# A change to a kernel

A Trainium2 kernel in Tile. Each change is traced through the code before it is run; then its result is given, and at the end why.

## The inputs

From the reference program:

~~~python
D_MODEL = 1024
BATCH = 1
SEQ = 512
DEPTH = 2
SSM_GROUP = 16
N_GROUPS = D_MODEL // SSM_GROUP
SSM_STATE = 64
N_HEADS = 16
HEAD_DIM = D_MODEL // N_HEADS
ATTN_DIM = N_HEADS * HEAD_DIM
D_FF = 4 * D_MODEL
Q_BLOCK = 128
N_A_LAYERS = DEPTH // 2
N_B_LAYERS = DEPTH - N_A_LAYERS
RMS_EPS = 1e-6
DT_MIN = 1e-3
DT_MAX = 1e-1
kernel_name = "s5_fox_yoco_hybrid_trunk"
_drawn_inputs = setup_inputs
def setup_inputs(seed: int = 0) -> dict:
    key = jax.random.key(seed)
    ks = jax.random.split(key, 20)
    f32 = jnp.float32
    def nrm(k, shape, scale):
        return scale * jax.random.normal(k, shape, f32)
    x = nrm(ks[0], (BATCH, SEQ, D_MODEL), 1.0)
    mix_norm = 1.0 + nrm(ks[1], (DEPTH, D_MODEL), 0.05)
    mlp_norm = 1.0 + nrm(ks[2], (DEPTH, D_MODEL), 0.05)
    mlp_w1 = nrm(ks[3], (DEPTH, D_MODEL, D_FF), D_MODEL ** -0.5)
    mlp_w2 = nrm(ks[4], (DEPTH, D_FF, D_MODEL), 0.5 * D_FF ** -0.5)
    ssm_log_dt = jax.random.uniform(ks[5], (N_A_LAYERS, N_GROUPS), f32,
                                    math.log(DT_MIN), math.log(DT_MAX))
    ssm_a_re = -0.5 + nrm(ks[6], (N_A_LAYERS, N_GROUPS, SSM_STATE), 0.01)
    ssm_a_im = math.pi * jnp.arange(SSM_STATE, dtype=f32) + nrm(ks[7], (N_A_LAYERS, N_GROUPS, SSM_STATE), 0.01)
    ssm_b_re = nrm(ks[8], (N_A_LAYERS, N_GROUPS, SSM_STATE, SSM_GROUP), (2 * SSM_GROUP) ** -0.5)
    ssm_b_im = nrm(ks[9], (N_A_LAYERS, N_GROUPS, SSM_STATE, SSM_GROUP), (2 * SSM_GROUP) ** -0.5)
    ssm_c_re = nrm(ks[10], (N_A_LAYERS, N_GROUPS, SSM_GROUP, SSM_STATE), (2 * SSM_STATE) ** -0.5)
    ssm_c_im = nrm(ks[11], (N_A_LAYERS, N_GROUPS, SSM_GROUP, SSM_STATE), (2 * SSM_STATE) ** -0.5)
    ssm_d = nrm(ks[12], (N_A_LAYERS, D_MODEL), 1.0)
    ssm_w_glu = nrm(ks[13], (N_A_LAYERS, D_MODEL, 2 * D_MODEL), D_MODEL ** -0.5)
    kv_norm = 1.0 + nrm(ks[14], (D_MODEL,), 0.05)
    w_kvf = nrm(ks[15], (D_MODEL, 2 * ATTN_DIM + N_HEADS), D_MODEL ** -0.5)
    b_f = jax.random.uniform(ks[16], (N_HEADS,), f32, 0.5, 3.0)
    attn_wq = nrm(ks[17], (N_B_LAYERS, D_MODEL, ATTN_DIM), D_MODEL ** -0.5)
    attn_wo = nrm(ks[18], (N_B_LAYERS, ATTN_DIM, D_MODEL), ATTN_DIM ** -0.5)
    final_norm = 1.0 + nrm(ks[19], (D_MODEL,), 0.05)
    return {"x": x, "mix_norm": mix_norm, "mlp_norm": mlp_norm, "mlp_w1": mlp_w1, "mlp_w2": mlp_w2,
            "ssm_log_dt": ssm_log_dt, "ssm_a_re": ssm_a_re, "ssm_a_im": ssm_a_im,
            "ssm_b_re": ssm_b_re, "ssm_b_im": ssm_b_im, "ssm_c_re": ssm_c_re, "ssm_c_im": ssm_c_im,
            "ssm_d": ssm_d, "ssm_w_glu": ssm_w_glu, "kv_norm": kv_norm, "w_kvf": w_kvf, "b_f": b_f,
            "attn_wq": attn_wq, "attn_wo": attn_wo, "final_norm": final_norm}
def setup_inputs(seed=0):
    import zlib
    import numpy as np
    out = dict(_drawn_inputs(seed))
    spreads = {}
    factors = {'ssm_a_re': 8.0,
     'ssm_b_re': 3.267,
     'ssm_b_im': 3.243,
     'ssm_c_re': 3.226,
     'ssm_c_im': 3.295}
    for name, (base, spread) in spreads.items():
        noise = np.random.default_rng([zlib.crc32(name.encode()), seed]).standard_normal(out[name].shape)
        drawn = base * np.exp(spread * noise) if base else spread * noise
        out[name] = __import__('jax').numpy.asarray(drawn.astype(out[name].dtype))
    for name, factor in factors.items():
        out[name] = (out[name] * factor).astype(out[name].dtype)
    return out
~~~

## The kernel

This version passes the check below. Parts that the changes do not touch are left out, as marked.

~~~python
import math
from contextlib import ExitStack
import concourse.bass as bass
import concourse.tile as tile
from concourse import mybir
from concourse.masks import make_identity
F32 = mybir.dt.float32
F32R = mybir.dt.float32r
I32 = mybir.dt.int32
AF = mybir.ActivationFunctionType
ALU = mybir.AluOpType
AX = mybir.AxisListType
PSUM = bass.MemoryType.PSUM
P = 128
SEQ = 512
D = 1024
KT = D // P
FF = 4096
NG = 64
GC = 16
NS = 64
T = 8
NCH = SEQ // T
GB = 8
NB = NG // GB
NH = 16
HD = 64
EPS = 1e-6
MAGIC = 12582912.0
TWO_PI = 2.0 * math.pi
UPTO = None
def body(tc, x, mix_norm, mlp_norm, mlp_w1, mlp_w2, log_dt, a_re, a_im, b_re, b_im,
         c_re, c_im, ssm_d, w_glu, kv_norm, w_kvf, b_f, wq, wo, final_norm, out):
    nc = tc.nc
    V, S, G, TE, DMA = nc.vector, nc.scalar, nc.gpsimd, nc.tensor, nc.sync
    with ExitStack() as ctx:
        cp = ctx.enter_context(tc.tile_pool(name="cp", bufs=1))
        ap_ = ctx.enter_context(tc.tile_pool(name="ap", bufs=9))
        stp = ctx.enter_context(tc.tile_pool(name="stp", bufs=3))
        wqp = ctx.enter_context(tc.tile_pool(name="wqp", bufs=4))
        ps = ctx.enter_context(tc.tile_pool(name="ps", bufs=8, space=PSUM))
        def act_t(name):
            return ap_.tile([P, 2, SEQ], F32R, name=name, tag="act")
        def pst(name):
            return ps.tile([P, 512], F32, name=name, tag="ps")
        ident = cp.tile([P, P], F32, name="ident")
        make_identity(nc, ident)
        ones = cp.tile([P, P], F32, name="ones")
        G.memset(ones, 1.0)
        gl = cp.tile([4 * KT, P], F32, name="gl")
        def rsqrt_mean(pool, ss, n, shape, tagp):
            a = pool.tile(shape, F32, name=tagp + "a", tag=tagp + "a")
            V.tensor_scalar(a, ss, 1.0 / n, EPS, ALU.mult, ALU.add)
            ah = pool.tile(shape, F32, name=tagp + "ah", tag=tagp + "ah")
            V.tensor_scalar(ah, a, -0.5, None, ALU.mult)
            y = pool.tile(shape, F32, name=tagp + "y", tag=tagp + "y")
            yi = y.bitcast(I32)
            V.tensor_scalar(yi, a.bitcast(I32), 1, None, ALU.logical_shift_right)
            V.tensor_scalar(yi, yi, -1.0, float(0x5F3759DF), ALU.mult, ALU.add)
            u = pool.tile(shape, F32, name=tagp + "u", tag=tagp + "u")
            for _ in range(4):
                V.tensor_tensor(u, y, y, op=ALU.mult)
                V.tensor_tensor(u, u, ah, op=ALU.mult)
                V.scalar_tensor_tensor(y, u, 1.5, y, op0=ALU.add, op1=ALU.mult)
            return y
        with ExitStack() as s5c:
            sp = s5c.enter_context(tc.tile_pool(name="sp", bufs=1))
            bp = s5c.enter_context(tc.tile_pool(name="bp", bufs=2))
            dp = s5c.enter_context(tc.tile_pool(name="dp", bufs=4, space=bass.MemoryType.DRAM))
            ldt = sp.tile([P, NG], F32, name="ldt")
            DMA.dma_start(ldt, log_dt[0].partition_broadcast(P))
            at = bp.tile([NG, 2, 2, NS], F32, name="at", tag="z", bufs=1)
# ... lines 73 to 75 left out
            def load_bc(sw):
                bc = wqp.tile([P, 2048], F32, name="bc", tag="wq")
                bcb = bc[0:64].rearrange("g (h e) -> g h e", h=2)
                bcc = bc[64:128].rearrange("g (c h p) -> g c h p", h=2, p=NS)
                for h in range(2):
                    b, c = ((b_re, c_re), (b_im, c_im))[(h + sw) % 2]
                    DMA.dma_start(bcb[:, h, :], b[0].rearrange("g p c -> g (p c)"))
                    DMA.dma_start(bcc[:, :, h, :], c[0])
                bcs.append((bcb, bcc))
            load_bc(0)
            xth = [wqp.tile([P, T // 2, 512], F32, name="xt", tag="wq") for _ in range(2)]
# ... lines 87 to 91 left out
            gbc = bp.tile([P, D], F32, name="gbc", tag="tB", bufs=2)
            DMA.dma_start(gbc, mix_norm[0].partition_broadcast(P))
            load_bc(1)
            def xt(t):
                return xth[t // 4][:, t % 4, :]
            dg = sp.tile([NG, 2, GC], F32, name="dg")
# ... lines 98 to 101 left out
            sg = sp.tile([P, 6], F32, name="sg")
# ... lines 103 to 108 left out
            V.memset(sg[:, 4:5], MAGIC)
            V.memset(sg[:, 3:4], 0.5 * math.pi)
            S.activation(sg[:, 5:6], sg[:, 0:1], AF.Sin)
            jt = sp.tile([P, T + 1], F32, name="jt")
            for m in range(T + 1):
                G.memset(jt[:, m:m + 1], float(m))
            dup = sp.tile([P, 64], F32, name="dup")
            G.tensor_copy(dup[0:64], ident[0:64, 0:64])
            G.tensor_copy(dup[64:128], ident[64:128, 64:128])
            ti = sp.tile([P, 1], I32, name="ti")
# ... lines 119 to 122 left out
            ab = sp.tile([P, 2, NG], F32, name="ab")
            S.activation(ab, pa[:, 0:128].rearrange("p (h g) -> p h g", h=2), AF.Copy)
            are, aim = ab[:, 0, :], ab[:, 1, :]
            def small(name):
                return sp.tile([P, NG], F32, name=name)
            def exp_acc(dst, src):
                n, r, q = small(dst.name + "n"), small(dst.name + "r"), small(dst.name + "q")
                V.tensor_scalar(n, src, 1.0 / math.log(2.0), MAGIC, ALU.mult, ALU.add)
                V.tensor_scalar(n, n, MAGIC, -126.0, ALU.subtract, ALU.max)
                V.tensor_scalar(n, n, 127.0, None, ALU.min)
                V.scalar_tensor_tensor(r, n, -0.693359375, src, op0=ALU.mult, op1=ALU.add)
                V.scalar_tensor_tensor(r, n, 2.12194440e-4, r, op0=ALU.mult, op1=ALU.add)
                V.tensor_scalar(q, r, 1.0 / 5040.0, None, ALU.mult)
                for f in (720.0, 120.0, 24.0, 6.0, 2.0, 1.0):
                    V.scalar_tensor_tensor(q, q, 1.0 / f, r, op0=ALU.add, op1=ALU.mult)
                V.tensor_scalar(n.bitcast(I32), n, 127.0, 8388608.0, ALU.add, ALU.mult)
                V.scalar_tensor_tensor(dst.t, q, 1.0, n, op0=ALU.add, op1=ALU.mult)
            class Dst:
                def __init__(self, name):
                    self.name, self.t = name, small(name)
            def bcast(ap, n):
                return ap.unsqueeze(2).broadcast_to([P, NG, n])
            def brow(ap):
                return ap.unsqueeze(1).broadcast_to([P, NG, ap.shape[-1]])
            def reduce(a, k):
                V.tensor_scalar(k, a, MAGIC, MAGIC, ALU.add, ALU.subtract)
                V.tensor_tensor(a, a, k, op=ALU.subtract)
            dt_ = Dst("dtt")
            exp_acc(dt_, ldt)
            dtt = dt_.t
            ard, th = small("ard"), small("th")
            V.tensor_tensor(th, aim, dtt, op=ALU.mult)
            G.tensor_tensor(ard, are, dtt, op=ALU.mult)
# ... lines 156 to 162 left out
            tmp = [bp.tile([P, 2, NG, T], F32, name="tmp", tag=tg, bufs=nb)
# ... lines 164 to 174 left out
            tA = [sp.tile([P, NG, T], F32, name=f"tA{i}") for i in range(2)]
            rr = Dst("rr")
            exp_acc(rr, ard)
            V.reciprocal(RN[:, :, 0], rr.t)
            G.tensor_copy(RP[:, :, 0], rr.t)
# ... lines 180 to 183 left out
            tk = bp.tile([P, NG, T], F32, name="tk", tag="P2", bufs=2)
            for i, f in ((0, f8), (1, f64)):
                G.tensor_tensor(tA[i], bcast(f, T), brow(jt[:, 0:T]), op=ALU.mult)
                G.tensor_scalar(tk, tA[i], MAGIC, MAGIC, ALU.add, ALU.subtract)
                G.tensor_tensor(tA[i], tA[i], tk, op=ALU.subtract)
            r8 = small("r8")
            G.tensor_copy(r8, RP[:, :, T - 1])
            den, cr, ci, t1 = small("den"), small("cr"), small("ci"), small("t1")
            wr, wi, t2 = small("wr"), small("wi"), small("t2")
# ... lines 193 to 196 left out
            V.tensor_tensor(wr, rr.t, CM[:, :, 0], op=ALU.mult)
            V.tensor_scalar(wr, wr, 1.0, None, ALU.subtract)
            V.tensor_tensor(wi, rr.t, SM[:, :, 0], op=ALU.mult)
# ... lines 200 to 207 left out
            ML = sp.tile([P, 4, NG, T], F32, name="ML")
# ... lines 209 to 214 left out
            V.tensor_tensor(M2, MI, bcast(cr, T), op=ALU.mult)
            V.tensor_tensor(kk, MR, bcast(ci, T), op=ALU.mult)
            V.tensor_tensor(M2, M2, kk, op=ALU.add)
            V.tensor_scalar(M2, M2, sg[:, 0:1], None, ALU.mult)
            V.scalar_tensor_tensor(L1, RP, sg[:, 1:2], CM, op0=ALU.mult, op1=ALU.mult)
            V.scalar_tensor_tensor(L2, RP, -1.0, SM, op0=ALU.mult, op1=ALU.mult)
            XY = sp.tile([P, 4, NG, GC], F32, name="XY")
            gview = gbc.rearrange("p (g c) -> p g c", c=GC)
            for sw in range(2):
                for half in range(2):
                    px = pst("px")
                    for c8 in range(8):
                        c = half * 8 + c8
                        src = bcs[sw][0].rearrange("g h (p c) -> g (h p) c", c=GC)[:, :, c]
                        TE.transpose(px[:, c8 * 64:(c8 + 1) * 64], src, ident[0:64, 0:64])
                    V.tensor_tensor(XY[:, sw, :, half * 8:half * 8 + 8].rearrange("p g c -> p c g"),
                                    px.rearrange("p (c g) -> p c g", g=NG),
                                    gview[:, :, half * 8:half * 8 + 8].rearrange("p g c -> p c g"),
                                    op=ALU.mult)
                for half in range(2):
                    px = pst("px")
                    for c8 in range(8):
                        c = half * 8 + c8
                        TE.transpose(px[:, c8 * 64:(c8 + 1) * 64], bcs[sw][1][:, c], ident[64:128, 64:128])
                    S.activation(XY[:, 2 + sw, :, half * 8:half * 8 + 8].rearrange("p g c -> p c g"),
                                 px.rearrange("p (c g) -> p c g", g=NG), AF.Copy)
            W = {}
            def bm(m, b):
                return m[:, b * GB:(b + 1) * GB, :].unsqueeze(2).broadcast_to([P, GB, GC, T])
            def bx(n, b):
                return XY[:, n, b * GB:(b + 1) * GB, :].unsqueeze(3).broadcast_to([P, GB, GC, T])
            SRC = {"Win": (M1, M2, 0), "Wout": (L1, L2, 2)}
            def a_mul(nm_, b, part):
                m1, m2_, n = SRC[nm_]
                if part == 0:
                    if nm_ == "Win":
                        W[nm_, b] = bp.tile([P, GB, GC, T], F32, name="Win", tag="Win", bufs=3)
                    else:
                        W["TW", b] = wqp.tile([P, 2, GB, GC, T], F32, name="TW", tag="wq")
                        W[nm_, b] = W["TW", b][:, 0]
                    V.tensor_tensor(W[nm_, b], bm(m1, b), bx(n, b), op=ALU.mult)
                else:
                    W["tB", nm_] = bp.tile([P, GB, GC, T], F32, name="tB", tag="tB", bufs=2)
                    V.tensor_tensor(W["tB", nm_], bm(m2_, b), bx(n + 1, b), op=ALU.mult)
            def a_add(nm_, b):
                G.tensor_tensor(W[nm_, b], W[nm_, b], W["tB", nm_], op=ALU.add)
            CS = {}
            def fl(ap):
                return ap.rearrange("p g j -> p (g j)")
            def tables(q):
                gs = slice(q * GB, (q + 1) * GB)
                cs_t = ap_.tile([P, 2, GB, NCH], F32, name="cs", tag="act")
                CS[q] = cs_t
                an = bp.tile([P, GB, T, T], F32, name="an", tag="an", bufs=1)
                kn = bp.tile([P, GB, T, T], F32, name="kn", tag="kn", bufs=1)
                G.tensor_tensor(an, tA[1][:, gs, :].unsqueeze(3).broadcast_to([P, GB, T, T]),
                                tA[0][:, gs, :].unsqueeze(2).broadcast_to([P, GB, T, T]), op=ALU.add)
                af, kf = an.rearrange("p g a b -> p (g a b)"), kn.rearrange("p g a b -> p (g a b)")
                S.activation(kf, af, AF.Identity, bias=sg[:, 4:5])
                V.scalar_tensor_tensor(af, kf, MAGIC, af, op0=ALU.subtract, op1=ALU.subtract)
                S.activation(fl(cs_t[:, 1]), af, AF.Sin, scale=sg[:, 2:3])
                S.activation(kf, af, AF.Abs)
                S.activation(fl(cs_t[:, 0]), kf, AF.Sin, scale=-TWO_PI, bias=sg[:, 3:4])
            with tc.high_priority():
                ss = sp.tile([P, T], F32, name="ss")
                junk = bp.tile([P, 512], F32, name="junk", tag="P3", bufs=2)
                for t in range(T):
                    S.activation(junk, xt(t), AF.Square, accum_out=ss[:, t:t + 1])
                pn = pst("pn")
                for h in range(2):
                    TE.matmul(pn[h * 64:(h + 1) * 64, 0:T], dup, ss, start=True, stop=True)
                rx = rsqrt_mean(sp, pn[:, 0:T], float(D), [P, T], "rx")
                xsh = [ap_.tile([P, GB, GC, T], F32, name="xs", tag="act") for _ in range(4)]
                for q in range(4):
                    for t in range(T):
                        src = xt(t)[:, q * P:q * P + P].rearrange("p (g c) -> p g c", c=GC)
                        if t % 2:
                            S.activation(xsh[q][:, :, :, t], src, AF.Copy, scale=rx[:, t:t + 1])
                        else:
                            G.tensor_scalar(xsh[q][:, :, :, t], src, rx[:, t:t + 1], None, ALU.mult)
            tf = sp.tile([P, 1], F32, name="tf")
            V.tensor_scalar(ti, ti, T - 1, None, ALU.bitwise_and)
            V.tensor_copy(tf, ti)
            mask = sp.tile([P, GC, T], F32, name="mask")
            V.tensor_scalar(mask, jt[:, 0:T].unsqueeze(1).broadcast_to([P, GC, T]), tf, None, ALU.is_ge)
            drep = sp.tile([NG, GC, T], F32, name="drep")
# ... lines 301 to 306 left out
            Uall = sp.tile([P, NG, NCH], F32, name="Uall")
            def make_u(b):
                hs = slice((b // 4) * 64, (b // 4) * 64 + 64)
                pu = pst("pu")
                for g in range(GB):
                    TE.transpose(pu[:, g * 64:(g + 1) * 64], xsh[b % 4][hs, g], ident[hs, hs])
                S.activation(Uall[:, b * GB:(b + 1) * GB, :], pu.rearrange("p (g j) -> p g j", g=GB), AF.Copy)
            def g2(name, bufs=1):
                return bp.tile([P, GB, NCH], F32, name=name, tag=name, bufs=bufs)
            WT, TP, DD, DS, DEC, PP, YU, YZ = {}, {}, {}, {}, {}, {}, {}, {}
            Z = []
            def b_pw(b):
                WT[b] = bp.tile([P, GB, P], F32, name="WinT", tag="WinT", bufs=2)
                for hf in range(2):
                    pw = pst("pw")
                    for g4 in range(4):
                        TE.transpose(pw[:, g4 * P:(g4 + 1) * P], W["Win", b][:, hf * 4 + g4], ident)
                    S.activation(WT[b][:, hf * 4:hf * 4 + 4, :], pw.rearrange("p (g c) -> p g c", g=4), AF.Copy)
            def b_pt(b):
                TP[b] = [pst("pt") for _ in range(2)]
                for g in range(GB):
                    TE.matmul(TP[b][g // 4][:, (g % 4) * P:(g % 4 + 1) * P], W["Win", b][:, g], W["Wout", b][:, g],
                              start=True, stop=True)
            def b_toep(b):
                Toep = W["TW", b][:, 1].rearrange("p g c t -> p g (c t)")
                for hf in range(2):
                    V.tensor_tensor(Toep[:, hf * 4:hf * 4 + 4, :], TP[b][hf].rearrange("p (g c) -> p g c", g=4),
                                    mask.rearrange("p c t -> p (c t)").unsqueeze(1).broadcast_to([P, 4, P]),
                                    op=ALU.mult)
                TP[b] = Toep
            def swap(dst, src):
                DMA.dma_start(dst[0:64], src[64:128])
                DMA.dma_start(dst[64:128], src[0:64])
            def c_dec(b):
                DEC[b] = g2("dec")
                S.activation(DEC[b], r8[:, b * GB:(b + 1) * GB].unsqueeze(2).broadcast_to([P, GB, NCH]), AF.Copy)
                G.memset(DEC[b][:, :, NCH - 1:NCH], 0.0)
            def c_pd(b):
                pd = pst("pd")
                for g in range(GB):
                    TE.matmul(pd[:, g * 64:(g + 1) * 64], WT[b][:, g], Uall[:, b * GB + g, :],
                              start=True, stop=True)
                DD[b], DS[b] = g2("dd", 2), g2("ds", 2)
                S.activation(fl(DD[b]), pd, AF.Copy)
                swap(DS[b], DD[b])
            def c_cos(b):
                G.tensor_tensor(DD[b], DD[b], CS[b][:, 0], op=ALU.mult)
            def c_scan(b):
                V.tensor_tensor(DS[b], DS[b], CS[b][:, 1], op=ALU.mult)
                V.tensor_tensor(DD[b], DD[b], DS[b], op=ALU.add)
                tz = bp.tile([P, GB * NCH + 1], F32, name="tz", tag="tz", bufs=1)
                V.memset(tz[:, 0:1], 0.0)
                V.tensor_tensor_scan(tz[:, 1:GB * NCH + 1], fl(DD[b]), fl(DEC[b]), 0.0, op0=ALU.add, op1=ALU.mult)
                tzs = tz[:, 0:GB * NCH].rearrange("p (g j) -> p g j", g=GB)
                P1, P2, P3 = g2("P1", 2), g2("P2", 2), g2("P3", 2)
                V.tensor_tensor(P2, tzs, CS[b][:, 1], op=ALU.mult)
                swap(P3, P2)
                G.tensor_tensor(P1, tzs, CS[b][:, 0], op=ALU.mult)
                PP[b] = (P1, P3)
            def c_padd(b):
                G.tensor_tensor(PP[b][0], PP[b][0], PP[b][1], op=ALU.add)
            def d_ud(b):
                gs = slice(b * GB, (b + 1) * GB)
                YU[b] = g2("UD", 2)
                G.tensor_tensor(YU[b], Uall[:, gs, :], Dk[:, gs].unsqueeze(2).broadcast_to([P, GB, NCH]),
                                op=ALU.mult)
            def d_py(b):
                py = pst("py")
                for g in range(GB):
                    cs = slice(g * 64, (g + 1) * 64)
                    TE.matmul(py[:, cs], TP[b][:, g], Uall[:, b * GB + g, :], start=True, stop=False)
                    TE.matmul(py[:, cs], W["Wout", b][:, g], PP[b][0][:, g, :], start=False, stop=True)
                YZ[b] = py
            def d_yv(b):
                V.tensor_tensor(YU[b], YZ[b].rearrange("p (g j) -> p g j", g=GB), YU[b], op=ALU.add)
                yz = bp.tile([P, T, NCH], F32, name="yz", tag="yz", bufs=2)
                scr = dp.tile([GB, P, NCH], F32, name="scr", tag="scr")
                DMA.dma_start(scr.rearrange("g q j -> q g j"), YU[b])
                DMA.dma_start(yz, scr.rearrange("g (c t) j -> (g c) t j", t=T))
                YZ[b] = yz
            def e_gelu(b):
                z = bp.tile([P, SEQ], F32, name="z", tag="z", bufs=1)
                S.activation(z.rearrange("p (j t) -> p t j", t=T), YZ[b], AF.Gelu_apprx_tanh)
                zt = act_t("zt")
                Z.append(zt)
                S.activation(zt[:, 0], z, AF.Copy)
                V.tensor_tensor(zt[:, 1], z, zt[:, 0].bitcast(F32), op=ALU.subtract)
            def on(fn, b, *a):
                if 0 <= b < NB:
                    fn(*(a[:1] + (b,) + a[1:]) if a else (b,))
            for b in range(2):
                a_mul("Win", b, 0)
                a_mul("Win", b, 1)
                a_add("Win", b)
                a_mul("Wout", b, 0)
                a_mul("Wout", b, 1)
                a_add("Wout", b)
                if b == 0:
                    make_u(0)
                    b_pw(0)
                    b_pt(0)
                    b_toep(0)
                    c_dec(0)
            make_u(4)
            for b in range(NB):
                tables(b)
                if b not in (0, 4):
                    make_u(b)
            ENG = {mybir.EngineType.PE, mybir.EngineType.DVE, mybir.EngineType.Activation, mybir.EngineType.Pool}
            with tc.manual_schedule(engines=ENG):
                for n in range(NB + 2):
                    on(c_pd, n)
                    on(c_padd, n - 1)
                    on(d_ud, n)
                    on(c_cos, n)
                    on(b_pw, n + 1)
                    on(a_mul, n + 2, "Win", 0)
                    on(a_mul, n + 2, "Win", 1)
                    on(a_add, n + 2, "Win")
                    on(b_pt, n + 1)
                    on(d_py, n - 1)
                    on(a_mul, n + 2, "Wout", 0)
                    on(a_mul, n + 2, "Wout", 1)
                    on(a_add, n + 2, "Wout")
                    on(c_scan, n)
                    on(b_toep, n + 1)
                    on(d_yv, n - 1)
                    on(c_dec, n + 1)
                    on(e_gelu, n - 2)
        pg = pst("pg")
        TE.transpose(pg[:, 0:4 * KT], gl, ident[0:4 * KT, 0:4 * KT])
        gains = cp.tile([P, 4, KT], F32, name="gains")
        V.tensor_copy(gains, pg[:, 0:4 * KT].rearrange("p (i k) -> p i k", i=4))
        def dump(tiles):
            for k in range(KT):
                zz = stp.tile([P, SEQ], F32, name="zz", tag="zz")
                V.tensor_copy(zz, tiles[k])
                DMA.dma_start(out[0].rearrange("t (k p) -> k p t", p=P)[k], zz)
        if UPTO == "z":
            for k in range(KT):
                zz = stp.tile([P, SEQ], F32, name="zz", tag="zz")
# ... lines 448 to 450 left out
        hp = ctx.enter_context(tc.tile_pool(name="hp", bufs=1))
        m2 = ctx.enter_context(tc.tile_pool(name="m2", bufs=2))
        kvp = ctx.enter_context(tc.tile_pool(name="kvp", bufs=1))
        def act2_t(name):
            return m2.tile([P, 2, SEQ], F32R, name=name, tag="act2", bufs=8)
        def tmp_t(name, bufs=4):
            return m2.tile([P, SEQ], F32, name=name, tag="tmp", bufs=bufs)
        def wchunk(w, r0, c0):
            st = stp.tile([P, 4, 256], F32, name="st", tag="st")
            DMA.dma_start(st, w[r0:r0 + 512, c0:c0 + 256].rearrange("(k p) n -> p k n", p=P))
            wt = wqp.tile([P, 2, 4, 256], F32R, name="wt", tag="wq")
            S.activation(wt[:, 0], st, AF.Copy)
            V.tensor_tensor(wt[:, 1], st, wt[:, 0].bitcast(F32), op=ALU.subtract)
            return wt
        PASSES = ((0, 0), (0, 1), (1, 0))
        def gemm_pair(w, r0, c0, acts, pts):
            for _ in gemm_pieces(w, r0, c0, acts, pts):
                pass
        def gemm_pieces(w, r0, c0, acts, pts):
            for kh in range(2):
                wt = wchunk(w, r0 + kh * 512, c0)
                for m in range(2):
                    yield
                    n = 0
                    for k in range(4):
                        for a, b in PASSES:
                            TE.matmul(pts[m], wt[:, a, k, m * P:(m + 1) * P], acts[kh * 4 + k][:, b],
                                      start=(kh == 0 and n == 0), stop=(kh == 1 and n == 11))
                            n += 1
        def split_act(dst, src):
            S.activation(dst[:, 0], src, AF.Copy)
            V.tensor_tensor(dst[:, 1], src, dst[:, 0].bitcast(F32), op=ALU.subtract)
        def split_gain(dst, k, gi):
            g = gains[:, gi, k:k + 1]
            S.activation(dst[:, 0], hT[:, k, :], AF.Copy, scale=g)
            V.scalar_tensor_tensor(dst[:, 1], hT[:, k, :], g, dst[:, 0].bitcast(F32),
                                   op0=ALU.mult, op1=ALU.subtract)
        class Norm:
            def __init__(self):
                self.ss = None
            def add(self, k):
                sq = tmp_t("sq")
                S.activation(sq, hT[:, k, :], AF.Square)
                if self.ss is None:
                    self.ss = m2.tile([P, SEQ], F32, name="ssum", tag="ssum", bufs=1)
                    G.tensor_copy(self.ss, sq)
                else:
                    G.tensor_tensor(self.ss, self.ss, sq, op=ALU.add)
            def finish(self, bc=True):
# ... lines 500 to 511 left out
                rbc = m2.tile([P, SEQ], F32, name="rbc", tag="rbc", bufs=1)
                S.activation(rbc, pb, AF.Copy)
                return rv, rbc
        hT = hp.tile([P, KT, SEQ], F32, name="hT")
        for h in range(2):
            xr = []
            for i in range(2):
                xr.append(m2.tile([P, 2, 512], F32, name="xr", tag="pT", bufs=2))
# ... lines 520 to 526 left out
        H = []
# ... lines 528 to 547 left out
        def mlp(layer, H, rbc, after):
            for q in range(4):
                A = []
# ... lines 551 to 570 left out
        HK, HQ = [], []
        nm = Norm()
        def after0(m):
            nm.add(m)
            h = act2_t("hk")
            split_gain(h, m, 1)
            HK.append(h)
# ... lines 578 to 586 left out
        wf = m2.tile([P, KT, NH], F32, name="wf", tag="tmp", bufs=4)
        DMA.dma_start(wf, w_kvf[:, 2 * D:2 * D + NH].rearrange("(k p) n -> p k n", p=P))
        wfp = wqp.tile([P, 2, KT, P], F32R, name="wfp", tag="wq")
# ... lines 590 to 594 left out
        bft = m2.tile([P, 1], F32, name="bft", bufs=1)
# ... lines 596 to 605 left out
        V.tensor_tensor(fx, pf, rbc, op=ALU.mult)
# ... lines 607 to 612 left out
        V.tensor_tensor(fa, fx, fa, op=ALU.add)
# ... lines 614 to 616 left out
        NF = kvp.tile([P, SEQ], F32R, name="NF")
# ... lines 618 to 620 left out
        sel = kvp.tile([P, NH], F32R, name="sel")
# ... lines 622 to 624 left out
        identr = kvp.tile([P, P], F32R, name="identr")
        V.tensor_copy(identr, ident)
        mneg = m2.tile([P, P], F32, name="mneg", tag="tmp", bufs=4)
        G.memset(mneg, 0.0)
        G.affine_select(mneg, mneg, pattern=[[-1, P]], compare_op=ALU.is_ge, fill=-float(2 ** 100),
                        base=0, channel_multiplier=1)
        mneg_r = kvp.tile([P, P], F32R, name="mneg_r")
        V.tensor_copy(mneg_r, mneg)
        VT, KTt, QT, OT = {}, {}, {}, []
        def v_chunk(cc):
            VT[cc] = kvp.tile([P, 4, 4, 2, HD], F32R, name="vt", tag="vt", bufs=2)
# ... lines 636 to 650 left out
        def k_chunk(cc):
            pk = [pst("pk") for _ in range(2)]
            yield from gemm_pieces(w_kvf, 0, cc * 256, HK, pk)
            for j in range(2):
                t = tmp_t("kq")
                V.tensor_tensor(t, pk[j], rbc, op=ALU.mult)
                KTt[cc * 2 + j] = act_t("kt")
                split_act(KTt[cc * 2 + j], t)
        def q_chunk(cc):
            pk = [pst("pk") for _ in range(2)]
            yield from gemm_pieces(wq[0], 0, cc * 256, HQ, pk)
            for j in range(2):
                t = tmp_t("kq")
                V.scalar_tensor_tensor(t, pk[j], HD ** -0.5, rbc, op0=ALU.mult, op1=ALU.mult)
                QT[cc * 2 + j] = kvp.tile([P, 2, SEQ], F32R, name="qt", tag="qt", bufs=8)
                split_act(QT[cc * 2 + j], t)
        def run(*gens):
            for g in gens:
                for _ in g:
                    pass
        def st_s(hd, i):
# ... lines 672 to 682 left out
            mx = m2.tile([P, 3], F32, name="mx", tag="mx", bufs=6)
            V.tensor_reduce(mx[:, 0:1], psx[:, 0:n], AX.X, ALU.max, negate=True)
            pb_ = m2.tile([P, SEQ], F32, name="prob", tag="prob", bufs=3)
# ... lines 686 to 689 left out
        def st_t(pb_, i):
            n = P * (i + 1)
            ptp = pst("ptp")
            for kt in range(i + 1):
                TE.transpose(ptp[:, kt * P:(kt + 1) * P], pb_[:, kt * P:(kt + 1) * P], ident)
            pT = m2.tile([P, 2, SEQ], F32R, name="pT", tag="pT", bufs=2)
            S.activation(pT[:, 0, 0:n], ptp[:, 0:n], AF.Copy)
            V.tensor_tensor(pT[:, 1, 0:n], ptp[:, 0:n], pT[:, 0, 0:n].bitcast(F32), op=ALU.subtract)
            return pT
# ... lines 699 to 721 left out
        def fillers():
            for cc in range(1, 4):
                for g in (v_chunk(cc), k_chunk(cc)):
                    for _ in g:
                        yield cc
# ... lines 727 to 744 left out
        H = []
# ... lines 746 to 761 left out
        gf = kvp.tile([P, D], F32, name="gf", tag="qt", bufs=8)
        DMA.dma_start(gf, final_norm.partition_broadcast(P))
        mlp(1, H, rbc, nm.add)
        rv, _ = nm.finish(False)
# ... lines 766 to 774 left out
_INS = ["x", "mix_norm", "mlp_norm", "mlp_w1", "mlp_w2", "ssm_log_dt", "ssm_a_re", "ssm_a_im",
        "ssm_b_re", "ssm_b_im", "ssm_c_re", "ssm_c_im", "ssm_d", "ssm_w_glu", "kv_norm", "w_kvf",
        "b_f", "attn_wq", "attn_wo", "final_norm"]
_OUTS = [((1, SEQ, D), "float32")]
def kernel(**inputs):
# ... lines 780 to 786 left out
    for name in _INS:
        a = _np.ascontiguousarray(inputs[name])
        arrays[f"in_{name}_dram"] = a
        args.append(nc.dram_tensor(f"in_{name}_dram", a.shape, _mybir.dt.from_np(a.dtype),
                                   kind="ExternalInput").ap())
    for i, (shape, dtype) in enumerate(_OUTS):
        dt = _mybir.dt.from_np(_np.dtype(dtype))
        args.append(nc.dram_tensor(f"out_{i}_dram", shape, dt, kind="ExternalOutput").ap())
# ... lines 795 to 799 left out
~~~

## The check

Each version is built for the chip and then run in the instruction-level simulator with its race detector on. The run must end, and the outputs must be finite and agree with the reference within bounds. A version can fail by a data race, a semaphore race, a deadlock, NaN or inf, wrong values, a read of memory that it has not written, or a refusal by the build. The simulator fills memory that was never written with NaN and refuses most reads of bytes that still belong to an earlier tile. Tile gives a tile its slot at its first write; tiles of one tag take their slots in the order in which the code first writes them, while other ready work may be reordered; a deadlock over slots is found when the kernel is built.

## Change 1, to the kernel above

~~~diff
--- before.py
+++ after.py
@@ -99,6 +99,8 @@
             DMA.dma_start(dg[:, 1, :], mix_norm[0].rearrange("(g c) -> g c", c=GC))
             for i, gsrc in enumerate((mlp_norm[0], kv_norm, mix_norm[1], mlp_norm[1])):
                 DMA.dma_start(gl[i * KT:(i + 1) * KT, :], gsrc.rearrange("(k p) -> k p", p=P))
+            ENG = {mybir.EngineType.PE, mybir.EngineType.DVE, mybir.EngineType.Activation, mybir.EngineType.Pool}
+            s5c.enter_context(tc.manual_schedule(engines=ENG))
             sg = sp.tile([P, 6], F32, name="sg")
             V.memset(sg[0:64, 0:1], -1.0)
             V.memset(sg[64:128, 0:1], 1.0)
@@ -106,8 +108,8 @@
             V.memset(sg[64:128, 1:2], -1.0)
             V.memset(sg[0:64, 2:3], -TWO_PI)
             V.memset(sg[64:128, 2:3], TWO_PI)
+            V.memset(sg[:, 3:4], 0.5 * math.pi)
             V.memset(sg[:, 4:5], MAGIC)
-            V.memset(sg[:, 3:4], 0.5 * math.pi)
             S.activation(sg[:, 5:6], sg[:, 0:1], AF.Sin)
             jt = sp.tile([P, T + 1], F32, name="jt")
             for m in range(T + 1):
@@ -125,8 +127,8 @@
             are, aim = ab[:, 0, :], ab[:, 1, :]
             def small(name):
                 return sp.tile([P, NG], F32, name=name)
-            def exp_acc(dst, src):
-                n, r, q = small(dst.name + "n"), small(dst.name + "r"), small(dst.name + "q")
+            def exp_acc(dst, src, tagp):
+                n, r, q = small(tagp + "n"), small(tagp + "r"), small(tagp + "q")
                 V.tensor_scalar(n, src, 1.0 / math.log(2.0), MAGIC, ALU.mult, ALU.add)
                 V.tensor_scalar(n, n, MAGIC, -126.0, ALU.subtract, ALU.max)
                 V.tensor_scalar(n, n, 127.0, None, ALU.min)
@@ -136,10 +138,7 @@
                 for f in (720.0, 120.0, 24.0, 6.0, 2.0, 1.0):
                     V.scalar_tensor_tensor(q, q, 1.0 / f, r, op0=ALU.add, op1=ALU.mult)
                 V.tensor_scalar(n.bitcast(I32), n, 127.0, 8388608.0, ALU.add, ALU.mult)
-                V.scalar_tensor_tensor(dst.t, q, 1.0, n, op0=ALU.add, op1=ALU.mult)
-            class Dst:
-                def __init__(self, name):
-                    self.name, self.t = name, small(name)
+                V.scalar_tensor_tensor(dst, q, 1.0, n, op0=ALU.add, op1=ALU.mult)
             def bcast(ap, n):
                 return ap.unsqueeze(2).broadcast_to([P, NG, n])
             def brow(ap):
@@ -147,12 +146,13 @@
             def reduce(a, k):
                 V.tensor_scalar(k, a, MAGIC, MAGIC, ALU.add, ALU.subtract)
                 V.tensor_tensor(a, a, k, op=ALU.subtract)
-            dt_ = Dst("dtt")
-            exp_acc(dt_, ldt)
-            dtt = dt_.t
+            def fl(ap):
+                return ap.rearrange("p g j -> p (g j)")
+            dtt = small("dtt")
+            exp_acc(dtt, ldt, "ed")
             ard, th = small("ard"), small("th")
+            G.tensor_tensor(ard, are, dtt, op=ALU.mult)
             V.tensor_tensor(th, aim, dtt, op=ALU.mult)
-            G.tensor_tensor(ard, are, dtt, op=ALU.mult)
             k1, f1 = small("k1"), small("f1")
             V.tensor_scalar(k1, th, 1.0 / TWO_PI, MAGIC, ALU.mult, ALU.add)
             V.tensor_scalar(k1, k1, MAGIC, None, ALU.subtract)
@@ -173,30 +173,58 @@
             V.tensor_scalar(f64, f8, 8.0, None, ALU.mult)
             reduce(f64, k1)
             tA = [sp.tile([P, NG, T], F32, name=f"tA{i}") for i in range(2)]
-            rr = Dst("rr")
-            exp_acc(rr, ard)
-            V.reciprocal(RN[:, :, 0], rr.t)
-            G.tensor_copy(RP[:, :, 0], rr.t)
+            tks = [bp.tile([P, NG, T], F32, name="tk", tag="P2", bufs=2) for i in range(2)]
+            for i, f in ((0, f8), (1, f64)):
+                G.tensor_tensor(tA[i], bcast(f, T), brow(jt[:, 0:T]), op=ALU.mult)
+            XY = sp.tile([P, 4, NG, GC], F32, name="XY")
+            gview = gbc.rearrange("p (g c) -> p g c", c=GC)
+            def xy_b(sw, half):
+                px = pst("px")
+                for c8 in range(8):
+                    c = half * 8 + c8
+                    src = bcs[sw][0].rearrange("g h (p c) -> g (h p) c", c=GC)[:, :, c]
+                    TE.transpose(px[:, c8 * 64:(c8 + 1) * 64], src, ident[0:64, 0:64])
+                return px
+            def xy_b2(sw, half, px):
+                V.tensor_tensor(XY[:, sw, :, half * 8:half * 8 + 8].rearrange("p g c -> p c g"),
+                                px.rearrange("p (c g) -> p c g", g=NG),
+                                gview[:, :, half * 8:half * 8 + 8].rearrange("p g c -> p c g"), op=ALU.mult)
+            def xy_c(sw, half):
+                px = pst("px")
+                for c8 in range(8):
+                    c = half * 8 + c8
+                    TE.transpose(px[:, c8 * 64:(c8 + 1) * 64], bcs[sw][1][:, c], ident[64:128, 64:128])
+                S.activation(XY[:, 2 + sw, :, half * 8:half * 8 + 8].rearrange("p g c -> p c g"),
+                             px.rearrange("p (c g) -> p c g", g=NG), AF.Copy)
+            pxb = [xy_b(0, 0), xy_b(0, 1)]
+            xy_c(0, 0)
+            xy_c(0, 1)
+            ss = sp.tile([P, T], F32, name="ss")
+            junk = bp.tile([P, 512], F32, name="junk", tag="P3", bufs=2)
+            for t in range(T):
+                S.activation(junk, xt(t), AF.Square, accum_out=ss[:, t:t + 1])
+            pn = pst("pn")
+            for h in range(2):
+                TE.matmul(pn[h * 64:(h + 1) * 64, 0:T], dup, ss, start=True, stop=True)
+            den, cr, ci, t1 = small("den"), small("cr"), small("ci"), small("t1")
+            wr, wi, t2 = small("wr"), small("wi"), small("t2")
+            rr = small("rr")
+            exp_acc(rr, ard, "er")
+            V.reciprocal(RN[:, :, 0], rr)
+            V.tensor_copy(RP[:, :, 0], rr)
             for R in (RN, RP):
                 V.tensor_tensor(R[:, :, 1], R[:, :, 0], R[:, :, 0], op=ALU.mult)
                 V.tensor_tensor(R[:, :, 2:4], R[:, :, 0:2], bcast(R[:, :, 1], 2), op=ALU.mult)
                 V.tensor_tensor(R[:, :, 4:8], R[:, :, 0:4], bcast(R[:, :, 3], 4), op=ALU.mult)
-            tk = bp.tile([P, NG, T], F32, name="tk", tag="P2", bufs=2)
-            for i, f in ((0, f8), (1, f64)):
-                G.tensor_tensor(tA[i], bcast(f, T), brow(jt[:, 0:T]), op=ALU.mult)
-                G.tensor_scalar(tk, tA[i], MAGIC, MAGIC, ALU.add, ALU.subtract)
-                G.tensor_tensor(tA[i], tA[i], tk, op=ALU.subtract)
             r8 = small("r8")
             G.tensor_copy(r8, RP[:, :, T - 1])
-            den, cr, ci, t1 = small("den"), small("cr"), small("ci"), small("t1")
-            wr, wi, t2 = small("wr"), small("wi"), small("t2")
             V.tensor_tensor(den, are, are, op=ALU.mult)
             V.tensor_tensor(t1, aim, aim, op=ALU.mult)
             V.tensor_tensor(den, den, t1, op=ALU.add)
             V.reciprocal(den, den)
-            V.tensor_tensor(wr, rr.t, CM[:, :, 0], op=ALU.mult)
+            V.tensor_tensor(wr, rr, CM[:, :, 0], op=ALU.mult)
             V.tensor_scalar(wr, wr, 1.0, None, ALU.subtract)
-            V.tensor_tensor(wi, rr.t, SM[:, :, 0], op=ALU.mult)
+            V.tensor_tensor(wi, rr, SM[:, :, 0], op=ALU.mult)
             V.tensor_tensor(cr, wr, are, op=ALU.mult)
             V.tensor_tensor(t1, wi, aim, op=ALU.mult)
             V.tensor_tensor(ci, wi, are, op=ALU.mult)
@@ -212,32 +240,8 @@
             V.tensor_tensor(M1, MR, bcast(cr, T), op=ALU.mult)
             V.tensor_tensor(kk, MI, bcast(ci, T), op=ALU.mult)
             V.tensor_tensor(M1, M1, kk, op=ALU.subtract)
-            V.tensor_tensor(M2, MI, bcast(cr, T), op=ALU.mult)
-            V.tensor_tensor(kk, MR, bcast(ci, T), op=ALU.mult)
-            V.tensor_tensor(M2, M2, kk, op=ALU.add)
-            V.tensor_scalar(M2, M2, sg[:, 0:1], None, ALU.mult)
-            V.scalar_tensor_tensor(L1, RP, sg[:, 1:2], CM, op0=ALU.mult, op1=ALU.mult)
-            V.scalar_tensor_tensor(L2, RP, -1.0, SM, op0=ALU.mult, op1=ALU.mult)
-            XY = sp.tile([P, 4, NG, GC], F32, name="XY")
-            gview = gbc.rearrange("p (g c) -> p g c", c=GC)
-            for sw in range(2):
-                for half in range(2):
-                    px = pst("px")
-                    for c8 in range(8):
-                        c = half * 8 + c8
-                        src = bcs[sw][0].rearrange("g h (p c) -> g (h p) c", c=GC)[:, :, c]
-                        TE.transpose(px[:, c8 * 64:(c8 + 1) * 64], src, ident[0:64, 0:64])
-                    V.tensor_tensor(XY[:, sw, :, half * 8:half * 8 + 8].rearrange("p g c -> p c g"),
-                                    px.rearrange("p (c g) -> p c g", g=NG),
-                                    gview[:, :, half * 8:half * 8 + 8].rearrange("p g c -> p c g"),
-                                    op=ALU.mult)
-                for half in range(2):
-                    px = pst("px")
-                    for c8 in range(8):
-                        c = half * 8 + c8
-                        TE.transpose(px[:, c8 * 64:(c8 + 1) * 64], bcs[sw][1][:, c], ident[64:128, 64:128])
-                    S.activation(XY[:, 2 + sw, :, half * 8:half * 8 + 8].rearrange("p g c -> p c g"),
-                                 px.rearrange("p (c g) -> p c g", g=NG), AF.Copy)
+            xy_b2(0, 0, pxb[0])
+            xy_b2(0, 1, pxb[1])
             W = {}
             def bm(m, b):
                 return m[:, b * GB:(b + 1) * GB, :].unsqueeze(2).broadcast_to([P, GB, GC, T])
@@ -259,39 +263,69 @@
             def a_add(nm_, b):
                 G.tensor_tensor(W[nm_, b], W[nm_, b], W["tB", nm_], op=ALU.add)
             CS = {}
-            def fl(ap):
-                return ap.rearrange("p g j -> p (g j)")
-            def tables(q):
+            def tab1(q):
                 gs = slice(q * GB, (q + 1) * GB)
-                cs_t = ap_.tile([P, 2, GB, NCH], F32, name="cs", tag="act")
-                CS[q] = cs_t
-                an = bp.tile([P, GB, T, T], F32, name="an", tag="an", bufs=1)
-                kn = bp.tile([P, GB, T, T], F32, name="kn", tag="kn", bufs=1)
+                an = bp.tile([P, GB, T, T], F32, name="an", tag="an", bufs=2)
+                kn = bp.tile([P, GB, T, T], F32, name="kn", tag="kn", bufs=2)
                 G.tensor_tensor(an, tA[1][:, gs, :].unsqueeze(3).broadcast_to([P, GB, T, T]),
                                 tA[0][:, gs, :].unsqueeze(2).broadcast_to([P, GB, T, T]), op=ALU.add)
                 af, kf = an.rearrange("p g a b -> p (g a b)"), kn.rearrange("p g a b -> p (g a b)")
                 S.activation(kf, af, AF.Identity, bias=sg[:, 4:5])
+                CS[q] = (af, kf)
+            def tab2(q):
+                af, kf = CS[q]
                 V.scalar_tensor_tensor(af, kf, MAGIC, af, op0=ALU.subtract, op1=ALU.subtract)
+            def tab3(q):
+                af, kf = CS[q]
+                cs_t = ap_.tile([P, 2, GB, NCH], F32, name="cs", tag="act")
                 S.activation(fl(cs_t[:, 1]), af, AF.Sin, scale=sg[:, 2:3])
                 S.activation(kf, af, AF.Abs)
                 S.activation(fl(cs_t[:, 0]), kf, AF.Sin, scale=-TWO_PI, bias=sg[:, 3:4])
-            with tc.high_priority():
-                ss = sp.tile([P, T], F32, name="ss")
-                junk = bp.tile([P, 512], F32, name="junk", tag="P3", bufs=2)
+                CS[q] = cs_t
+            rx = rsqrt_mean(sp, pn[:, 0:T], float(D), [P, T], "rx")
+            xsh = [wqp.tile([P, NG // 4, GC, T], F32, name="xs", tag="wq") for _ in range(2)]
+            def make_xs(q):
                 for t in range(T):
-                    S.activation(junk, xt(t), AF.Square, accum_out=ss[:, t:t + 1])
-                pn = pst("pn")
-                for h in range(2):
-                    TE.matmul(pn[h * 64:(h + 1) * 64, 0:T], dup, ss, start=True, stop=True)
-                rx = rsqrt_mean(sp, pn[:, 0:T], float(D), [P, T], "rx")
-                xsh = [ap_.tile([P, GB, GC, T], F32, name="xs", tag="act") for _ in range(4)]
-                for q in range(4):
-                    for t in range(T):
-                        src = xt(t)[:, q * P:q * P + P].rearrange("p (g c) -> p g c", c=GC)
-                        if t % 2:
-                            S.activation(xsh[q][:, :, :, t], src, AF.Copy, scale=rx[:, t:t + 1])
-                        else:
-                            G.tensor_scalar(xsh[q][:, :, :, t], src, rx[:, t:t + 1], None, ALU.mult)
+                    src = xt(t)[:, q * 256:q * 256 + 256].rearrange("p (g c) -> p g c", c=GC)
+                    if t % 2:
+                        S.activation(xsh[q][:, :, :, t], src, AF.Copy, scale=rx[:, t:t + 1])
+                    else:
+                        V.tensor_scalar(xsh[q][:, :, :, t], src, rx[:, t:t + 1], None, ALU.mult)
+            Uall = sp.tile([P, NG, NCH], F32, name="Uall")
+            def make_u(b):
+                hs = slice((b // 4) * 64, (b // 4) * 64 + 64)
+                pu = pst("pu")
+                for g in range(GB):
+                    gg = (b % 4) * GB + g
+                    TE.transpose(pu[:, g * 64:(g + 1) * 64], xsh[gg // 16][hs, gg % 16], ident[hs, hs])
+                S.activation(Uall[:, b * GB:(b + 1) * GB, :], pu.rearrange("p (g j) -> p g j", g=GB), AF.Copy)
+            for i in range(2):
+                V.tensor_scalar(tks[i], tA[i], MAGIC, MAGIC, ALU.add, ALU.subtract)
+                G.tensor_tensor(tA[i], tA[i], tks[i], op=ALU.subtract)
+            make_xs(0)
+            V.tensor_tensor(M2, MI, bcast(cr, T), op=ALU.mult)
+            V.tensor_tensor(kk, MR, bcast(ci, T), op=ALU.mult)
+            V.tensor_tensor(M2, M2, kk, op=ALU.add)
+            V.tensor_scalar(M2, M2, sg[:, 0:1], None, ALU.mult)
+            V.scalar_tensor_tensor(L1, RP, sg[:, 1:2], CM, op0=ALU.mult, op1=ALU.mult)
+            V.scalar_tensor_tensor(L2, RP, -1.0, SM, op0=ALU.mult, op1=ALU.mult)
+            pxb = [xy_b(1, 0), xy_b(1, 1)]
+            xy_c(1, 0)
+            xy_c(1, 1)
+            make_u(0)
+            make_u(1)
+            a_mul("Win", 0, 0)
+            xy_b2(1, 0, pxb[0])
+            xy_b2(1, 1, pxb[1])
+            a_mul("Win", 0, 1)
+            a_add("Win", 0)
+            make_xs(1)
+            a_mul("Wout", 0, 0)
+            a_mul("Wout", 0, 1)
+            a_add("Wout", 0)
+            tab1(0)
+            tab2(0)
+            tab3(0)
             tf = sp.tile([P, 1], F32, name="tf")
             V.tensor_scalar(ti, ti, T - 1, None, ALU.bitwise_and)
             V.tensor_copy(tf, ti)
@@ -304,13 +338,6 @@
             TE.transpose(pk[:, 0:64], drep, ident[0:64, 0:64])
             Dk = small("Dk")
             V.tensor_copy(Dk, pk[:, 0:64])
-            Uall = sp.tile([P, NG, NCH], F32, name="Uall")
-            def make_u(b):
-                hs = slice((b // 4) * 64, (b // 4) * 64 + 64)
-                pu = pst("pu")
-                for g in range(GB):
-                    TE.transpose(pu[:, g * 64:(g + 1) * 64], xsh[b % 4][hs, g], ident[hs, hs])
-                S.activation(Uall[:, b * GB:(b + 1) * GB, :], pu.rearrange("p (g j) -> p g j", g=GB), AF.Copy)
             def g2(name, bufs=1):
                 return bp.tile([P, GB, NCH], F32, name=name, tag=name, bufs=bufs)
             WT, TP, DD, DS, DEC, PP, YU, YZ = {}, {}, {}, {}, {}, {}, {}, {}
@@ -394,45 +421,45 @@
             def on(fn, b, *a):
                 if 0 <= b < NB:
                     fn(*(a[:1] + (b,) + a[1:]) if a else (b,))
-            for b in range(2):
-                a_mul("Win", b, 0)
-                a_mul("Win", b, 1)
-                a_add("Win", b)
-                a_mul("Wout", b, 0)
-                a_mul("Wout", b, 1)
-                a_add("Wout", b)
-                if b == 0:
-                    make_u(0)
-                    b_pw(0)
-                    b_pt(0)
-                    b_toep(0)
-                    c_dec(0)
-            make_u(4)
-            for b in range(NB):
-                tables(b)
-                if b not in (0, 4):
-                    make_u(b)
-            ENG = {mybir.EngineType.PE, mybir.EngineType.DVE, mybir.EngineType.Activation, mybir.EngineType.Pool}
-            with tc.manual_schedule(engines=ENG):
-                for n in range(NB + 2):
-                    on(c_pd, n)
-                    on(c_padd, n - 1)
-                    on(d_ud, n)
-                    on(c_cos, n)
-                    on(b_pw, n + 1)
-                    on(a_mul, n + 2, "Win", 0)
-                    on(a_mul, n + 2, "Win", 1)
-                    on(a_add, n + 2, "Win")
-                    on(b_pt, n + 1)
-                    on(d_py, n - 1)
-                    on(a_mul, n + 2, "Wout", 0)
-                    on(a_mul, n + 2, "Wout", 1)
-                    on(a_add, n + 2, "Wout")
-                    on(c_scan, n)
-                    on(b_toep, n + 1)
-                    on(d_yv, n - 1)
-                    on(c_dec, n + 1)
-                    on(e_gelu, n - 2)
+            b_pw(0)
+            b_pt(0)
+            a_mul("Win", 1, 0)
+            a_mul("Win", 1, 1)
+            a_add("Win", 1)
+            b_toep(0)
+            a_mul("Wout", 1, 0)
+            a_mul("Wout", 1, 1)
+            a_add("Wout", 1)
+            c_dec(0)
+            tab1(1)
+            tab2(1)
+            for b in range(2, NB):
+                make_u(b)
+            tab3(1)
+            for n in range(NB + 2):
+                on(c_pd, n)
+                on(c_padd, n - 1)
+                on(d_ud, n)
+                on(c_cos, n)
+                on(b_pw, n + 1)
+                on(a_mul, n + 2, "Win", 0)
+                on(a_mul, n + 2, "Win", 1)
+                on(a_add, n + 2, "Win")
+                on(b_pt, n + 1)
+                on(d_py, n - 1)
+                on(a_mul, n + 2, "Wout", 0)
+                on(a_mul, n + 2, "Wout", 1)
+                on(a_add, n + 2, "Wout")
+                on(c_scan, n)
+                on(b_toep, n + 1)
+                on(d_yv, n - 1)
+                on(c_dec, n + 1)
+                if n < 2:
+                    for q in range(2 + 3 * n, 5 + 3 * n):
+                        tab1(q)
+                        tab2(q)
+                        tab3(q)
+                on(e_gelu, n - 2)
         pg = pst("pg")
         TE.transpose(pg[:, 0:4 * KT], gl, ident[0:4 * KT, 0:4 * KT])
         gains = cp.tile([P, 4, KT], F32, name="gains")
~~~

### Trace

1. Hunks in order.
 - `ENG` and `s5c.enter_context(tc.manual_schedule(engines=ENG))` now cover all of the S5 section after the first loads.
 - Two `sg` memsets swap places.
 - `exp_acc(dst, src, tagp)` loses class `Dst`; its smalls are now `edn/edr/edq` and `ern/err/erq`.
 - `fl` moves up, and the `ard` and `th` products swap.
 - `tks` is two tiles of tag `P2`, and the `tA` products move up.
 - `XY` work becomes `xy_b`, `xy_b2`, `xy_c`. `ss`, `junk`, `pn` move up, and the copy into `RP[:, :, 0]` goes to V.
 - M2, L1, L2 move down. `tables` splits into `tab1/2/3`; `an`, `kn` go from 1 to 2 bufs.
 - `xsh` is two tiles of tag `wq` instead of four of tag `act`; `make_u` gets new indices, and even-`t` scaling moves from G to V.
 - The prologue is rewritten; `tab*` for blocks 2 to 7 enters the loop at n=0 and n=1.

2. Fixed order on four engines. Does any instruction need one that stands later in the text? If each read follows its write, and each slot is free at its first write with the program run sequentially, fixed engine queues cannot form a cycle. The following steps test those two conditions. The context is entered after `sp`, `bp`, `dp`, so it closes before they do.

3. Tag `wq`, 4 slots of 8192 bytes. The loads take bc0, xt0, xt1, bc1: all four. `xsh[0]` is first written in `make_xs(0)`. Its slot comes from bc0, whose last readers are `xy_b(0, 0)`, `xy_b(0, 1)`, `xy_c(0, 0)`, `xy_c(0, 1)`, all earlier. `xsh[1]` is first written in `make_xs(1)`; bc1 is last read by `xy_c(1, 1)`, earlier. TW0 is written by `a_mul("Wout", 0, 0)`, after `make_xs(1)` has finished with xt0 and xt1. TW1 takes the other. TW2 comes at n=0, after `for b in range(2, NB): make_u(b)` has ended both xs tiles. TW3 at n=1 takes the other xs slot. TW4 at n=2 needs TW0, whose last reader `d_py(0)` ran at n=1. At n=5, TW7 needs TW3, read by `d_py(3)` at n=4. No trip needs a fifth slot.

4. Size and indices of xs. `[P, NG // 4, GC, T]` is 16*16*8 = 2048 floats, one slot exactly. `make_xs(q)` reads columns q*256 to q*256+255 of the 512: 16 groups of 16. In `make_u`, b=0 gives gg 0..7, b=1 gives 8..15, both `xsh[0]`; these two run before `make_xs(1)`. b=2 gives gg 16..23, hence `xsh[1][.., 0..7]`. b=7 has `hs` 64..127 and gg 24..31, hence `xsh[1][.., 8..15]`. The old form had `xsh[b % 4][hs, g]` over 128-column pieces, and (b%4)*8+g names the same group. Values unchanged.

5. Tag `act`, 9 slots. Could 8 cs tiles plus zt overflow? cs0 and cs1 precede the loop, cs2..4 come at the end of n=0, cs5..7 at the end of n=1. cs0 ends in `c_scan(0)` at n=0. At n=2, after `c_scan(2)`, cs3..7 are live and zt0 makes six. At n=9 there are eight zt. Closed by `on(e_gelu, n - 2)` standing after `on(c_scan, n)`. `c_cos(2)` reads `CS[2]` at n=2, after `tab3(2)` at n=0; `c_cos(5)` follows `tab3(5)` at n=1. Block 1 is ready from the prologue.

6. `an`/`kn`. `CS[q] = (af, kf)` holds views, and each `tab3(q)` follows `tab1(q)` and `tab2(q)`. With 0 finished before 1 and 2..7 done one after another, at most one pair is live. `tab2` reads MAGIC plus angle and keeps the old arithmetic.

7. Tag `P2` and the `tks`. Both `tile()` calls stand early, but slots are given at `V.tensor_scalar(tks[i], ...)`. Each is last read by `G.tensor_tensor(tA[i], tA[i], tks[i], ...)` in the same trip, so even one free slot suffices. `tab1(0)` reads `tA` afterwards. `kk` and `tmp` have their allocation tags in left-out lines; no guess is made. All printed uses of RN, RP, CM, SM, MR, MI and `kk` end with L2, before `a_mul("Win", 0, 0)`.

8. Tag `tB`, 2 slots. `gbc` is last read by `xy_b2(1, 1, pxb[1])`. `a_mul("Win", 0, 1)` stands right after it, then `a_add` ends each tB. Tag `Win`, 3 slots: Win0 and Win1 in the prologue, Win2 at n=0; Win1 ends at `b_pt(1)`, n=0. Win3 at n=1 finds room.

9. PSUM, 8 slots. The first `pxb` pair stays held through `xy_c` (two tiles) and `pn`: at most 5. `pn` is released by `rsqrt_mean`. The second pair is held over two `xy_c` tiles and `pu` for blocks 0 and 1: 6. `xy_b2(1, ...)` releases them on V after `a_mul("Win", 0, 0)`, which waits on none of the PE work behind it. `b_pt(0)` holds 2 until `b_toep(0)`. In the loop: pd, pw twice, pt twice, py; py and pt are evacuated by V later in the same trip, the others by S straight away. Fits.

10. Reads before writes. `a_mul("Win", 0, 0)` reads XY[0] from `xy_b2(0, ..)` and M1. Part 1 reads XY[1] from `xy_b2(1, ..)` and M2. `Wout` reads XY[2], XY[3] from `xy_c`, plus L1 and L2. `make_xs` reads `rx`, computed just above. `b_toep(0)` reads `mask`, `d_ud(0)` reads `Dk`, `c_dec(0)` reads `r8`: all earlier. The pd matmul of block 0 reads `WT[0]` from `b_pw(0)`. Nothing is missing.

11. Names. Printed uses of `rr.t` and `dt_` all changed. `err`, `ern` and the rest collide with no printed name (`rr`, `rxa`, `rxu`).

12. Operand legality. Even-`t` scaling is a V `tensor_scalar` from SBUF with a `[P, 1]` scalar, which VectorE accepts by the Trainium skill's page on VectorE perf modes. `pn` and `px` are each the only PSUM input of their instruction. GpSimd touches SBUF only.

13. Space, since `an` and `kn` add 4096 bytes. cp 1664, ap_ 36864, stp 12288, wqp 32768: 83584. sp: XY 16384, Uall 16384, ML 8192, tA 4096, about 23 smalls 5888, mask and drep 1024, ab, ldt, dup, dg 1152, scraps about 300: 53420. bp: z 2048, Win 12288, tB 8192, an+kn 8192, WinT 8192, dd+ds 8192, dec 2048, tz 2080, P1+P2+P3 12288, UD 4096, yz 4096: 71712. The sum is 208716, against about 208 KiB from the Trainium skill's page "SBUF — State Buffer". About 4.2 KB is left, assuming `tmp` shares existing 4 KiB tags; that line is partly left out, so this is the thinnest margin.

14. DMA is not in `ENG`. `swap` and the `scr` traffic are unchanged; their tiles follow Tile's tracked dependencies. GpSimd consecutive instructions on `tA` stay within the same partitions.

15. Weighing. No certain fault appears. The riskiest new access is the first write of `xsh[0]` into a full `wq` pool, closed by `xy_c(0, 1)` standing before `make_xs(0)`; the remaining doubt is the space sum and the hidden `tmp` tags. The forecast is that it will pass.

Verdict before the run: it passes the check (chance of passing: 82 in 100).

### Result

The version passed the check.

## Why change 1 passed

A near version deadlocked:

~~~text
DeadlockException: Deadlock detected!
Tile st_1487 (needed by I-1488, InstDMACopy from kernel.py::487) is waiting for a slot of tag 'st' (without tag= or offset=, a tile's tag is its name) of pool 'stp' (bufs=3); all of that tag's slots are held by st_1398, st_1427, st_1458.
Tile xs_330 (needed by I-421, InstActivation from kernel.py::291) is waiting for a slot of tag 'wq' of pool 'wqp' (bufs=4); all of that tag's slots are held by TW_410, xs_329, xt_96, xt_97.
If the tiles on a line above must be live at the same time, raise bufs= for their tag or give some of them another tag.
  line 822, in kernel: with _tile.TileContext(nc, schedule_with_timeline_sim=True) as tc:
~~~

From that version to this one:

~~~diff
--- before.py
+++ after.py
@@ -316,12 +316,12 @@
             make_u(1)
             a_mul("Win", 0, 0)
-            a_mul("Wout", 0, 0)
             xy_b2(1, 0, pxb[0])
             xy_b2(1, 1, pxb[1])
             a_mul("Win", 0, 1)
+            a_add("Win", 0)
+            make_xs(1)
+            a_mul("Wout", 0, 0)
             a_mul("Wout", 0, 1)
-            a_add("Win", 0)
             a_add("Wout", 0)
-            make_xs(1)
             tab1(0)
             tab2(0)
~~~

The fragile place is tag `wq`, four slots, under an instruction order now fixed on PE, DVE, Activation and Pool. bc0's slot goes to `xsh[0]`. When `make_xs(1)` comes, bc1's slot must still be unclaimed, because both xt tiles are read by `make_xs(1)` itself and `xsh[0]` is still read by later `make_u` calls. In this version `make_xs(1)` stands before `a_mul("Wout", 0, 0)`, whose first write claims a `wq` slot for `TW`. So `xsh[1]` gets bc1's slot, xt0 and xt1 then end, and TW0 and TW1 take their places.

The near version wrote TW0 first. Its message shows exactly that set: `xs_330` waits while the slots are "held by TW_410, xs_329, xt_96, xt_97". The two xt tiles are released only after the waiting writes. TW0 is released only after `d_py(0)`, and `xs_329` only after `make_u(5)`, both later in the fixed order, so the wait closes on itself. The `st` line is likely a consequence further down. The slot count and holders come from the message. The order comes from the code, with the rule that Tile gives a slot at the first write.

On a chip. No chip run of this version is shown, and a pass in the simulator leaves that open.

The trace in hindsight. Step 3 decided it: "TW0 written by `a_mul("Wout", 0, 0)`, after `make_xs(1)` has finished with xt0 and xt1". Its slot walk up to TW7 recounts correctly, as does the byte sum of 208716 with its scraps rounded, which leaves about 4 KB. Step 15 is false in naming "the first write of `xsh[0]` into a full `wq` pool" as riskiest: by then bc0's printed readers stand earlier, and the near run broke at the second xs tile, whose line is `make_xs(1)` before `a_mul("Wout", 0, 0)`. Steps 7 and 13 rested on the left-out `tmp` tags; the pass settles that the pools fit and that the build finds no slot cycle there.

To carry over. When tiles move into a shared tag under `tc.manual_schedule`, list the holders at every first write in text order, and check that no long-lived tile takes the last free slot before a tile whose own writes release the others.
